# A change to a kernel

A Trainium2 kernel in raw Bass. Each change is traced through the code before it is run; then its result is given, and at the end why.

## The inputs

From the reference program:

~~~python
D_MODEL = 1024
BATCH = 1
SEQ = 512
DEPTH = 2
N_EVEN = (DEPTH + 1) // 2
N_ODD = DEPTH // 2
NORM_EPS = 1e-6
SSD_HEAD_DIM = 64
SSD_HEADS = 16
SSD_GROUPS = 2
SSD_HEADS_PER_GROUP = SSD_HEADS // SSD_GROUPS
SSD_STATE = 128
SSD_CHUNK = 128
CONV_WIDTH = 4
D_SSM = SSD_HEADS * SSD_HEAD_DIM
CONV_DIM = D_SSM + 2 * SSD_GROUPS * SSD_STATE
GLA_HEADS = 4
GLA_KEY_DIM = D_MODEL // 2
GLA_VAL_DIM = D_MODEL
GLA_HEAD_K = GLA_KEY_DIM // GLA_HEADS
GLA_HEAD_V = GLA_VAL_DIM // GLA_HEADS
GLA_GATE_RANK = 16
GLA_GATE_NORM = 16.0
GLA_CHUNK = 64
IN_SIZES = (D_SSM, CONV_DIM, SSD_HEADS, GLA_KEY_DIM, GLA_KEY_DIM, GLA_VAL_DIM, GLA_VAL_DIM, GLA_GATE_RANK)
IN_COLS = sum(IN_SIZES)
MIX_WIDTH = D_SSM + GLA_VAL_DIM
MLA_HEADS = 16
MLA_NOPE = 64
MLA_ROPE = 32
MLA_V = 64
MLA_Q_RANK = 384
MLA_KV_RANK = 256
ROPE_THETA = 10000.0
ATTN_BLOCK = 128
FFN_HIDDEN = -(-(8 * D_MODEL) // (3 * 256)) * 256
CHUNK = 64
N_MIXERS = 2
RET_HEADS = 4
RET_QK_DIM = 256
RET_V_DIM = 512
EPS = 1e-6
def setup_inputs(seed=0):
    out = dict(first_inputs(seed))
    for name, value in second_inputs(seed + 1).items():
        if name != "x":
            out[name + "_2"] = value
    return out
def setup_inputs(seed=0):
    import zlib
    import numpy as np
    out = dict(_drawn_inputs(seed))
    spreads = {}
    factors = {'ssd_norm': 3.488,
     'gla_norm': 5.521,
     'mix_norm_odd': 8.0,
     'q_lora_norm': 8.0,
     'kv_lora_norm': 8.0,
     'q_nope_norm': 8.0,
     'q_rope_norm': 8.0,
     'k_nope_norm': 8.0,
     'k_rope_norm': 8.0,
     'mix_norm_2': 3.027,
     'ffn_norm_2': 4.25,
     'ret_out_norm_2': 6.954,
     'sb_q_norm_2': 108.08,
     'sb_k_norm_2': 105.608}
    for name, (base, spread) in spreads.items():
        noise = np.random.default_rng([zlib.crc32(name.encode()), seed]).standard_normal(out[name].shape)
        drawn = base * np.exp(spread * noise) if base else spread * noise
        out[name] = jnp.asarray(drawn.astype(out[name].dtype))
    for name, factor in factors.items():
        out[name] = (out[name] * factor).astype(out[name].dtype)
    return out
~~~

## The kernel

This version passes the check below. Parts that the changes do not touch are left out, as marked.

~~~python
import itertools
from contextlib import ExitStack
import concourse.bass as bass
from concourse import mybir
ALU = mybir.AluOpType
ACT = mybir.ActivationFunctionType
F32 = mybir.dt.float32
F32R = mybir.dt.float32r
I32 = mybir.dt.int32
AX_X = mybir.AxisListType.X
P = 128
T = 512
TB = T // P
D = 1024
KD = D // P
EPS = 1e-6
CHUNK = 2048
HID = 2816
HALF = HID // P // 2
# ... lines 20 to 27 left out
LAYERS = ("ssd", "gla", "ffn0", "mla", "ffn1", "ret", "ffn2", "sb", "ffn3")
def constants():
    import numpy as np
    f = np.float32
    r = np.arange(P)
    c = {}
    c["ident"] = np.eye(P, dtype=f)
# ... lines 35 to 42 stand in the diff
    b = np.zeros((P, 96), f)
    b[:64, :64] = 1.0 / 64
    b[64:96, 64:96] = 1.0 / 32
    c["blk96"] = b
    rot = np.zeros((P, 96), f)
# ... lines 48 to 51 left out
    general = c
    t = np.arange(T)
    ssd = {"reset128": np.repeat((t % 128 != 0).astype(f)[None], P, 0)}
    gla = {"reset64": np.repeat((t % 64 != 0).astype(f)[None], P, 0)}
    pos = np.arange(T, dtype=f)
    inv = (f(1.0) / (f(10000.0) ** (np.arange(0, 32, 2, dtype=f) / f(32)))).astype(f)
    ang = (pos[None, :] * inv[:, None]).astype(f)
    cos = np.ones((P, T), f)
# ... lines 60 to 62 left out
    mla = {"mla_cos": cos, "mla_sin": sin}
    inv = (f(1.0) / (f(10000.0) ** (np.arange(0, 128, dtype=f) / f(128)))).astype(f)
    ang = (pos[None, :] * inv[:, None]).astype(f)
    ret = {"ret_cos": np.cos(ang).astype(f), "ret_sin": np.sin(ang).astype(f)}
    lg = np.log(1.0 - 2.0 ** (-5.0 - np.arange(RET_HEADS)))
# ... lines 68 to 74 stand in the diff
        at[name] = (n, a.shape[1])
        n += a.shape[1]
    return at, n
def block(w, rows, cols):
# ... lines 79 to 83 left out
    return np.concatenate(parts, axis=1)
def weight_chunks(i, layers):
    import numpy as np
    out = []
    def add(a):
# ... lines 89 to 213 left out
def build_program(nc, x_in, weights, general_in, param_in, phase_in, out, general_at, param_at, phase_at, layers):
# ... lines 215 to 219 left out
    with ExitStack() as stack:
        def sb(name, shape, dt=F32):
            return stack.enter_context(nc.sbuf_tensor(name, shape, dt))
        def sem(name):
            return stack.enter_context(nc.semaphore(name))
        x = sb("x", [P, KD, T])
        h_hi = sb("h_hi", [P, KD, T], F32R)
        h_lo = sb("h_lo", [P, KD, T], F32R)
        a_hi = sb("a_hi", [P, HALF, T], F32R)
        a_lo = sb("a_lo", [P, HALF, T], F32R)
        raw = sb("raw", [P, 2, CHUNK])
        w_hi = sb("w_hi", [P, 2, CHUNK], F32R)
# ... lines 232 to 236 left out
        ps = stack.enter_context(nc.psum_tensor("ps", [P, 8, T], F32))
        def const(name):
            at, n = general_at[name]
            return gen[:, at:at + n]
        def param(name, k=0, n=1):
            at, _ = param_at[name]
            return par[:, bass.ds(at + k, n)]
        used = [0]
        def take(n, **shape):
            at = used[0]
            used[0] += n
            assert used[0] <= scratch_len, (used[0], scratch_len)
            v = scr[:, at:at + n]
            if shape:
                names = " ".join(shape)
                v = v.rearrange(f"p ({names} rest) -> p {names} rest", **shape)
            return v
        ident, ones = const("ident"), const("ones")
        s_gen = sem("constants_loaded")
        s_phase = sem("phase_constants_loaded")
# ... lines 257 to 260 left out
        s_split = sem("chunk_split")
        s_used = sem("chunk_used")
# ... lines 263 to 269 left out
        s_res = sem("x_tile_updated")
        s_gate = sem("ffn_gate_scaled")
        s_silu = sem("ffn_silu_ready")
        s_ffn = sem("ffn_hidden_ready")
# ... lines 274 to 285 left out
        phase_order = [name for name in layers if name in phase_at]
# ... lines 287 to 307 left out
        def weight(slot, kb, ncols, k, c0, n, base=0):
            s = slice(base + k * ncols + c0, base + k * ncols + c0 + n)
            return w_hi[:, slot, s], w_lo[:, slot, s]
        def features(pe, out_ap, slot, ncols, c0, n, kb=KD, base=0, hi=h_hi, lo=h_lo, k0=0,
                     ready=None):
            return product(pe, out_ap, [(*weight(slot, kb, ncols, k, c0, n, base), hi[:, k0 + k, :], lo[:, k0 + k, :])
                                        for k in range(kb)], ready)
        def features2(pe, banks, slot, ready, hi=h_hi, lo=h_lo):
            for k in range(KD):
                pe.wait_ge(*ready[k])
                for half, bank in enumerate(banks):
                    wh, wl = weight(slot, KD, 256, k, half * P, P)
                    for i, (a, b) in enumerate(((wh, hi[:, k, :]), (wh, lo[:, k, :]), (wl, hi[:, k, :]))):
                        mm = pe.matmul(ps[:, bank, :], a, b, start=(k == 0 and i == 0), stop=(k == KD - 1 and i == 2))
            return mm
        def tokens(pe, out_ap, slot, ncols, c0, n, tb):
            s = slice(tb * P, (tb + 1) * P)
            terms = []
            for k in range(KD):
                wh, wl = weight(slot, KD, ncols, k, c0, n)
                terms.append((h_hi[:, k, s], h_lo[:, k, s], wh, wl))
            return product(pe, out_ap, terms)
        used[0] = 0
        norm_rstd = take(T)
        norm_tmp = take(4 * T, b=4)
        base_norm = used[0]
        norm_sq = scr[:, scratch_len - 8 * T:scratch_len].rearrange("p (k t) -> p k t", k=8)
        used[0] = 0
# ... lines 336 to 340 left out
        used[0] = base_norm
# ... lines 342 to 344 left out
        def phase_const(stage, name):
            at, n = phase_at[stage][name]
            return phase_buf[:, at:at + n]
        used[0] = 0
# ... lines 349 to 351 left out
        used[0] = base_norm + 512
# ... lines 353 to 381 left out
        s_conv, s_convo = sem("ssd_conv_summed"), sem("ssd_conv_out")
        s_bt, s_btok, s_cb, s_cbm = sem("ssd_b_turned"), sem("ssd_b_tokens"), sem("ssd_cb"), sem("ssd_cb_masked")
        s_bcur = sem("ssd_group_b")
        s_z = sem("ssd_z_silu")
# ... lines 386 to 388 left out
        s_y4, s_ysq, s_ysum, s_yr = sem("ssd_y_gated"), sem("ssd_y_square"), sem("ssd_y_mean"), sem("ssd_y_rstd")
        s_gcopy = sem("ssd_cur_released")
        used[0] = 0
# ... lines 392 to 397 left out
        used[0] = keep_gk
# ... lines 399 to 417 left out
        used[0] = base_norm + 1024
# ... lines 419 to 422 left out
        used[0] = base_norm + 1024
# ... lines 424 to 434 left out
        used[0] = 0
# ... lines 436 to 445 left out
        s_ms, s_mx, s_mp, s_mT, s_mpt = (sem("mla_scores"), sem("mla_max"), sem("mla_exp"),
# ... lines 447 to 449 left out
        used[0] = 0
# ... lines 451 to 454 left out
        used[0] = base_norm + 3072
# ... lines 456 to 459 left out
        RW = [T - kb * P for kb in range(TB)]
        RO = [sum(RW[:kb]) for kb in range(TB)]
# ... lines 462 to 464 left out
        s_rs, s_rp = sem("ret_scores"), sem("ret_scores_decayed")
        s_ro, s_rsq, s_rsum, s_rr, s_rdone = (sem("ret_o"), sem("ret_square"), sem("ret_square_summed"),
                                            sem("ret_rstd"), sem("ret_head_done"))
        r_oo = [r_q[:, 0, :], r_q[:, 1, :], r_k[:, 0, :], r_k[:, 1, :]]
# ... lines 469 to 492 stand in the diff
        def _(sp):
            sp.dma_start(x[:, :, :], x_in).then_inc(s_x, 16)
            for at, n_pairs, pair in chunk_runs(layers):
                with sp.Fori(at, at + n_pairs) as i:
                    for slot, width in enumerate(pair):
                        sp.wait_ge(s_split, 2 * i + slot + 1)
                        sp.dma_start(raw[:, slot, 0:width],
                                     weights[bass.ds(2 * i + slot, 1), :, 0:width].rearrange("a p n -> p (a n)"))\
                          .then_inc(s_raw[slot], 16)
            sp.wait_ge(s_res, 8 * n_res + 2)
            sp.dma_start(out, x[:, :, :]).then_inc(s_out, 16)
            sp.wait_ge(s_out, 16)
        def pieces(width):
            return [slice(at, min(at + T, width)) for at in range(0, width, T)]
        @block.gpsimd
        def _(pool):
            pool.sem_inc(s_split, 2)
            for at, n_pairs, pair in chunk_runs(layers):
                with pool.Fori(at, at + n_pairs) as i:
                    for slot, width in enumerate(pair):
                        pool.wait_ge(s_raw[slot], 16 * i + 16)
                        pool.wait_ge(s_used, 2 * i + slot + 1)
                        pool.sem_inc(s_begun, 1)
                        for piece in pieces(width):
                            ins = pool.tensor_copy(w_hi[:, slot, piece], raw[:, slot, piece])
                        ins.then_inc(s_hi, 1)
                        pool.wait_ge(s_hi, 2 * i + slot + 1)
                        for piece in pieces(width):
                            ins = pool.tensor_tensor(w_lo[:, slot, piece], raw[:, slot, piece],
                                                     w_hi[:, slot, piece].bitcast(F32), ALU.subtract)
                        ins.then_inc(s_split, 1)
        @block.tensor
        def _(pe):
            pe.sem_inc(s_used, 2)
# ... lines 527 to 534 left out
            def chunk_split(c):
                pe.wait_ge(s_split, c + 3)
            def h_ready(name):
                return {k: (s_h, 8 * norm_of[name] + k + 1) for k in range(KD)}
            def ffn(name):
                n = ffn_before[name]
                for half in range(2):
                    c0 = first_chunk[name] + 19 * half
                    u0 = HALF * (n + half)
                    def hidden(m, b, slot, ready=None):
                        chunk_split(c0 + m)
                        pe.wait_ge(s_ffn, u0 + m + 1)
                        if ready:
                            features2(pe, (b, 2 + b), slot, ready).then_inc(s_used, 1)
                            return
                        features(pe, ps[:, b, :], slot, 256, 0, P)
                        features(pe, ps[:, 2 + b, :], slot, 256, P, P).then_inc(s_used, 1)
# ... lines 552 to 557 left out
                    pe.wait_ge(s_ffn, u0 + HALF + 1)
# ... lines 559 to 573 left out
            def ssd(c0):
# ... lines 575 to 626 left out
                def mix(u, j):
                    ahead = j < 3
# ... lines 629 to 671 left out
                def proj_qk(hd):
                    chunk_split(c0 + 3 * hd)
                    pe.wait_ge(s_gqk, hd + 1)
                    features(pe, ps[:, 0, :], slot(hd, 0), 256, 0, P)
                    features(pe, ps[:, 1, :], slot(hd, 0), 256, P, P).then_inc(s_used, 1)
                def proj_v(hd, tb):
                    if tb == 0:
                        chunk_split(c0 + 3 * hd + 1)
                        pe.wait_ge(s_gv, hd + 1)
                    return tokens(pe, ps[:, 2 + tb // 2, (tb % 2) * 256:(tb % 2) * 256 + 256], slot(hd, 1), 256, 0, 256, tb)
# ... lines 682 to 743 left out
            def mla(c0):
# ... lines 745 to 753 left out
                for k in range(5):
                    bank = 6 if k < 3 else 7
# ... lines 756 to 759 left out
                def proj_q(u, j, e, ready=None):
                    if e == 0:
                        chunk_split(c0 + 3 + u)
                    features(pe, ps[b96, e, :], (c0 + 3 + j) % 2, 192, 96 * e, 96, kb=3,
                             ready=ready)
# ... lines 765 to 767 left out
                def proj_k(j):
                    product(pe, ps[:, 2, :], [(*kv_weights(j, k, 0), h_hi[:, 3 + k, :], h_lo[:, 3 + k, :])
                                              for k in range(2)])
                def proj_v(u, j):
                    pe.wait_ge(s_mv, u + 1)
                    for tb in range(TB):
                        s = slice(tb * P, (tb + 1) * P)
                        mm = product(pe, ps[:, 3, s], [(h_hi[:, 3 + k, s], h_lo[:, 3 + k, s], *kv_weights(j, k, P))
                                                       for k in range(2)])
                    mm.then_inc(s_used, 1)
                def means(u):
                    pe.wait_ge(s_mev, u + 1)
                    for e in range(2):
                        pe.matmul(ps[b96, e, :], const("blk96")[b96, :], m_sq[b96, e, :], start=True, stop=True)
                    pe.matmul(ps[:, 2, :], const("blk64"), m_sq[:, 2, :], start=True, stop=True).then_inc(s_mm, 1)
# ... lines 783 to 787 left out
                def scores(u, s):
                    e, qb = divmod(s, TB)
                    pe.wait_ge(s_mp, 8 * u + s + 1)
                    pe.matmul(ps[:, 4 + s % 2, 0:(qb + 1) * P], m_q[b96, e, qb * P:(qb + 1) * P],
                              m_k[b96, e, 0:(qb + 1) * P], start=True, stop=True).then_inc(s_ms, 1)
# ... lines 793 to 799 left out
                def weighted(u, e):
                    pe.wait_ge(s_mpt, 8 * u + 4 * e + 5)
                    if e == 0:
                        pe.wait_ge(s_mv, u + 2)
                        pe.wait_ge(s_mod, u + 1)
                    r = slice(64 * e, 64 * e + 64)
                    for qb in range(TB):
                        s = slice(qb * P, (qb + 1) * P)
                        for kb in range(qb + 1):
                            mm = pe.matmul(ps[:, 7, qb * P + 64 * e:qb * P + 64 * e + 64], m_pt[:, kb, s], m_v[:, kb, r],
                                           start=(kb == 0), stop=(kb == qb), skip_group_check=True)
                    mm.then_inc(s_mo, 1)
# ... lines 812 to 845 left out
                pe.matmul(ps[b96, 4, :], const("rot96")[b96, :], m_kx[b96, :], start=True, stop=True).then_inc(s_mkrot, 1)
# ... lines 847 to 856 left out
            def ret(c0, half):
                pe.wait_ge(s_res, 8 * (res_before["ret"] + half) + 2)
                def head(j):
# ... lines 860 to 864 left out
                    features2(pe, (0, 1), slot[0], h_ready("ret")).then_inc(s_used, 1)
# ... lines 866 to 868 left out
                    features(pe, ps[:, 3, :], slot[1], 256, P, P).then_inc(s_used, 1)
                    pe.wait_ge(s_rp, 4 * hd + 1)
                    pe.wait_ge(s_rsq, 4 * hd + 1)
                    for r in range(2):
# ... lines 873 to 876 left out
                        mm.then_inc(s_used, 1)
                    for r in range(2):
# ... lines 879 to 881 left out
                        features(pe, ps[:, 2 * r + 1, :], slot[4 + r], 256, P, P).then_inc(s_used, 1)
                    pe.wait_ge(s_rv, 2 * hd + 2)
                    for kb in range(TB):
                        if kb > 1:
                            pe.wait_ge(s_rp, 4 * hd + kb)
# ... lines 887 to 890 left out
                    def mean(v):
                        pe.wait_ge(s_rsq, 4 * hd + v + 2)
                        pe.matmul(ps[:, 3, :], ones, r_sq, start=(v == 0), stop=(v == 3)).then_inc(s_rsum, 1)
                    pe.wait_ge(s_rp, 4 * hd + 5)
                    pe.wait_ge(s_rg, 2 * hd + 3)
                    for v in range(4):
                        if v > 1:
                            pe.wait_ge(s_rsq, 4 * hd + v)
                        for kb in range(TB):
                            mm = pe.matmul(ps[:, 6 + v % 2, kb * P:T], r_v[:, kb, v * P:(v + 1) * P],
                                           r_p[:, RO[kb]:RO[kb] + RW[kb]], start=(kb == 0), stop=(kb == TB - 1),
                                           skip_group_check=True)
                        mm.then_inc(s_ro, 1)
                        if v:
                            mean(v - 1)
                    mean(3)
# ... lines 907 to 977 stand in the diff
            for name in layers:
                if has_norm(name) and not late_rstd(name):
                    norm(norm_of[name])
                if name.startswith("ffn"):
                    ffn(name)
                elif name == "ret":
                    for half in range(2):
                        c0 = first_chunk[name] + 16 * half
                        ret(c0, half)
                        residual(c0 + 12, res_before[name] + half, mix_before[name] + 8 * (half + 1))
                else:
                    {"ssd": ssd, "gla": gla, "mla": mla, "sb": stick}[name](first_chunk[name])
# ... lines 990 to 993 left out
        def _(act):
# ... lines 995 to 999 left out
            def settled():
                act.drain()
                return act
# ... lines 1003 to 1007 left out
            def load_phase(name):
                act.wait_ge(s_res, 8 * res_before[name] + 2)
                act.dma_start(phase_buf[:, 0:phase_len[name]], phase_in[name]).then_inc(s_phase, 16)
            def norm(name):
                n = norm_of[name]
                act.preload_act_table_set(LN_EXP)
                for k in range(KD):
                    act.wait_ge(s_res, 8 * (res_before[name] - 1) + k + 3 if res_before[name] else 2)
                    act.activation(norm_sq[:, k, :], x[:, k, :], ACT.Square).then_inc(s_sq, 1)
                    if late_rstd(name):
                        act.activation(h_hi[:, k, :], x[:, k, :], ACT.Copy, scale=param(gain_of[name], k)).then_inc(s_hh, 1)
# ... lines 1019 to 1024 left out
                for k in range(KD):
                    act.wait_ge(s_hn, 8 * early.index(name) + k + 1)
                    act.activation(h_hi[:, k, :], norm_tmp[:, k % 4, :], ACT.Copy).then_inc(s_hh, 1)
# ... lines 1028 to 1037 left out
            def wait_used(c):
                act.wait_ge(s_used, c + 3)
            def ssd(c0):
# ... lines 1041 to 1079 left out
            def gla(c0):
# ... lines 1081 to 1114 left out
            def mla(c0):
# ... lines 1116 to 1138 left out
                def rstds_exp():
                    settled().activation(m_r[0:96, 0:2, :], m_r[0:96, 0:2, :], ACT.Exp, scale=-0.5)
                    act.activation(m_r[:, 2, :], m_r[:, 2, :], ACT.Exp, scale=-0.5).then_inc(s_mr, 1)
                def v_copied(u):
                    act.wait_ge(s_mo, 2 * u + 1)
                    act.activation(m_v.rearrange("p t n -> p (t n)"), ps[:, 3, :], ACT.Copy).then_inc(s_mv, 1)
                def exps(u, s):
                    b, n = s % 2, (s % TB + 1) * P
                    act.wait_ge(s_mx, 8 * u + s + 1)
                    act.wait_ge(s_mT, 8 * u + s + 1)
                    act.activation(m_p[:, b, 0:n], ps[:, 4 + b, 0:n], ACT.Exp,
                                   bias=m_nb[:, b:b + 1], accum_out=m_rs[:, s // TB, s % TB:s % TB + 1]).then_inc(s_mp, 1)
                def copies(u, s):
# ... lines 1152 to 1154 left out
                    act.wait_ge(s_mT, 8 * u + s + 3)
# ... lines 1156 to 1182 left out
            def ret(c0, half):
                def head(j):
                    hd = 2 * half + j
                    c = c0 + 6 * j
                    for r in range(2):
                        act.drain()
                        wait_used(c + 2 + r)
                        act.activation(r_v[:, :, 256 * r:256 * r + 256],
                                       ps[:, 4 + 2 * r:6 + 2 * r, :].rearrange("p b (t n) -> p (b t) n", t=2),
                                       ACT.Copy).then_inc(s_rv, 1)
# ... lines 1193 to 1196 left out
                    for v in range(4):
                        act.wait_ge(s_ro, 4 * hd + v + 1)
                        act.wait_ge(s_rsum, 4 * hd + v + 1)
                        act.activation(r_sq, ps[:, 6 + v % 2, :], ACT.Square)
                        act.activation(r_oo[v], ps[:, 6 + v % 2, :], ACT.Copy).then_inc(s_rsq, 1)
                    act.drain()
                    act.wait_ge(s_rsum, 4 * hd + 5)
                    rstd(r_rstd, ps[:, 3, :], 1.0 / T).then_inc(s_rr, 1)
                with act.Fori(0, 2) as j:
# ... lines 1206 to 1249 stand in the diff
            for name in layers:
                if has_norm(name):
                    norm(name)
                else:
# ... lines 1254 to 1256 left out
                elif name == "ret":
                    for half in range(2):
                        ret(first_chunk[name] + 16 * half, half)
                else:
# ... lines 1261 to 1273 stand in the diff
            def wait_used(c):
                dve.wait_ge(s_used, c + 3)
            def settled():
                dve.drain()
                return dve
            def tile_of(buf, k):
                return buf[:, bass.ds(k, 1), :].rearrange("p a t -> p (a t)")
            def split(hi, lo, src):
# ... lines 1282 to 1284 left out
                return dve.tensor_tensor(lo, src, hi.bitcast(F32), ALU.subtract)
            def squares_added(n, k):
                dve.wait_ge(s_sq, 8 * n + k + 1)
                ins = settled().tensor_tensor(norm_sq[:, 0, :], norm_sq[:, 0, :], norm_sq[:, k, :], ALU.add)
                if k == KD - 3:
                    ins.then_inc(s_acc, 1)
            def gained_lo(name, k):
                dve.wait_ge(s_hh, 8 * norm_of[name] + k + 1)
                settled().scalar_tensor_tensor(h_lo[:, k, :], x[:, k, :], param(gain_of[name], k), h_hi[:, k, :].bitcast(F32),
                                               ALU.mult, ALU.subtract).then_inc(s_h, 1)
# ... lines 1295 to 1319 left out
            def ffn(name):
                for half in range(2):
                    c0 = first_chunk[name] + 19 * half
                    u0 = HALF * (ffn_before[name] + half)
                    def hidden(m, b):
# ... lines 1325 to 1333 left out
                        split(hi, lo, ffn_a).then_inc(s_ffn, 1)
# ... lines 1335 to 1356 left out
            def conv(bank, tile, n, slot):
# ... lines 1358 to 1361 left out
                for s in range(1, 4):
                    ins = settled().scalar_tensor_tensor(acc[:, s:], ps[:, bank, 0:T - s], w[3 - s], acc[:, s:],
                                                         ALU.mult, ALU.add)
                ins.then_inc(s_conv, 1)
            def ssd(c0):
# ... lines 1367 to 1371 left out
                settled().tensor_tensor_scan(d_cum[r, :], phase_const("ssd", "reset128")[r, :], d_t1[r, :], 0.0,
                                             ALU.mult, ALU.add).then_inc(s_cum, 1)
# ... lines 1374 to 1397 left out
                def segments(k):
                    dve.wait_ge(s_bc, k + 1)
                    for tb in range(TB):
                        s = slice(tb * P, (tb + 1) * P)
                        ins = dve.tensor_scalar(head_e[:, s], ps[:, 6, s], d_tok[:, 1, tb, bass.ds(k, 1)], 0.0,
# ... lines 1403 to 1413 left out
                def pair(g, u, j):
# ... lines 1415 to 1426 left out
                    for tb in range(1, TB - 1):
                        dve.drain()
                        for e in range(2):
                            s = slice(64 * e, 64 * e + 64)
                            ins = dve.scalar_tensor_tensor(prev[:, tb, s], prev[:, tb - 1, s],
# ... lines 1432 to 1462 left out
            def gla(c0):
# ... lines 1464 to 1473 left out
                    ins = dve.tensor_tensor_scan(g_cum[:, hh, :], phase_const("gla", "reset64"),
                                                 g_x[:, hh * T:(hh + 1) * T], 0.0, ALU.mult, ALU.add)
# ... lines 1476 to 1488 left out
                def mix(hd):
# ... lines 1490 to 1494 left out
                    for q in range(4):
                        dve.drain()
                        dve.wait_ge(s_gkv, 4 * hd + q + 1)
                        for c in range(2 * q, min(2 * q + 2, 7)):
# ... lines 1499 to 1501 left out
                            if c == 0:
                                ins = dve.tensor_copy(g_state[:, 1, :], kv)
                            else:
                                ins = dve.scalar_tensor_tensor(g_state[:, c + 1, :], g_state[:, c, :],
# ... lines 1506 to 1524 left out
            def mla(c0):
# ... lines 1526 to 1542 left out
                for e in range(2):
                    ins = dve.tensor_tensor(m_k[64:96, e, :], m_kx[64:96, :], m_csq[64:96, 3, :], ALU.add)
                ins.then_inc(s_mkdone, 1)
                def q_normed(u):
                    dve.drain()
                    dve.wait_ge(s_mr, u + 1)
                    for e in range(2):
                        ins = dve.scalar_tensor_tensor(m_raw[b96, e, :], m_raw[b96, e, :], m_qgain[b96, :],
# ... lines 1551 to 1571 left out
                def pair_scaled(u):
                    dve.drain()
                    dve.wait_ge(s_mp, 8 * u + 10)
# ... lines 1575 to 1581 left out
                def pair_out(u):
                    dve.drain()
                    dve.wait_ge(s_moT, u + 1)
                    dve.tensor_copy(m_of, ps[:, 7, :])
                    split(tile_of(a_hi, u), tile_of(a_lo, u), m_of).then_inc(s_mix, 1)
                    dve.drain().then_inc(s_mod, 1)
# ... lines 1588 to 1606 left out
            def ret(c0, half):
                if half == 0:
                    dve.wait_ge(s_phase, 16 * (phase_order.index("ret") + 1))
                cos, sin = phase_const("ret", "ret_cos"), phase_const("ret", "ret_sin")
                decay_at = phase_at["ret"]["decay0"][0]
                def head(j):
                    hd = 2 * half + j
                    c = c0 + 6 * j
                    for r, dst in enumerate((r_q, r_k)):
# ... lines 1616 to 1623 left out
                        dve.tensor_tensor(dst[:, 1, :], dst[:, 1, :], r_t[:, 1, :], ALU.add).then_inc(s_rq, 1)
                    for kb in range(TB):
                        dve.wait_ge(s_rs, 4 * hd + kb + 1)
                        dve.tensor_tensor(r_p[:, RO[kb]:RO[kb] + RW[kb]], ps[:, 4 + kb % 2, 0:RW[kb]],
                                          phase_buf[:, bass.ds(decay_at + T * hd, RW[kb])], ALU.mult).then_inc(s_rp, 1)
                    dve.wait_ge(s_rr, hd + 2)
                    dve.wait_ge(s_rg, 2 * hd + 3)
                    for v in range(4):
                        if v:
                            dve.drain()
                        dve.scalar_tensor_tensor(r_oo[v], r_oo[v], param("ret_norm", 4 * hd + v), r_rstd,
                                                 ALU.mult, ALU.mult)
                        settled().tensor_tensor(r_oo[v], r_oo[v], r_g[:, v, :], ALU.mult)
                        split(tile_of(a_hi, 4 * j + v), tile_of(a_lo, 4 * j + v), r_oo[v]).then_inc(s_mix, 1)
                    dve.drain().then_inc(s_rdone, 1)
                with dve.Fori(0, 2) as j:
# ... lines 1640 to 1680 stand in the diff
                    pair(i + 1, True, True)
                pair(7, True, False)
                pair_out(7)
            for name in layers:
# ... lines 1685 to 1688 left out
                elif name == "ret":
                    for half in range(2):
                        ret(first_chunk[name] + 16 * half, half)
                        residual(first_chunk[name] + 16 * half + 12, norm_after(name) if half else None)
                else:
                    {"ssd": ssd, "gla": gla, "mla": mla, "sb": stick}[name](first_chunk[name])
                    residual(first_chunk[name] + STAGE_CHUNKS[name] - 4, norm_after(name))
def kernel(**inputs):
    import numpy as np
    import concourse.bacc as bacc
# ... lines 1699 to 1705 stand in the diff
    param_at, _ = columns(params)
    phase_at = {k: columns(v)[0] for k, v in phases.items()}
    arrays = {
        "x_in": i["x"][0].reshape(T, KD, P).transpose(2, 1, 0),
        "weights": weight_chunks(i, LAYERS),
        "general": np.concatenate(list(general.values()), axis=1),
        "params": np.concatenate(list(params.values()), axis=1),
    }
    for k, v in phases.items():
# ... lines 1715 to 1717 left out
    ap = {k: nc.dram_tensor(k, a.shape, mybir.dt.from_np(a.dtype), kind="ExternalInput").ap() for k, a in arrays.items()}
# ... lines 1719 to 1723 left out
~~~

## The check

Each version is built for the chip and then run in the instruction-level simulator with its race detector on. The run must end, and the outputs must be finite and agree with the reference within bounds. A version can fail by a data race, a semaphore race, a deadlock, NaN or inf, wrong values, a read of memory that it has not written, or a refusal by the build. The simulator fills memory that was never written with NaN and refuses most reads of bytes that still belong to an earlier tile. The race detector takes semaphore waits and drains, with what follows from them, as order. Queue order serves between TensorE's matmuls and transposes, except in the row-tile case below; on another engine it does not order a compute instruction's write after an earlier compute instruction's read, whatever the distance. It also counts as data races, when nothing orders them, two engines on one PSUM bank and 32-partition quadrant, reads included; two matmuls from different row tiles of one tiling mode into one bank and quadrant; and two Pool instructions in which different Q7 cores both read or both write the same 16 partitions, the cores being counted from each operand's start partition. A wait on an engine's compute instruction covers its earlier compute instructions. Most reads of SBUF or PSUM bytes last written under another tensor's name are refused, padding included.

## Change 1, to the kernel above

~~~diff
--- before.py
+++ after.py
@@ -35,8 +35,6 @@
     c["ones"] = np.ones((P, P), f)
     c["blk64"] = (r[:, None] // 64 == r[None, :] // 64).astype(f)
     c["tri"] = (r[:, None] <= r[None, :]).astype(f)
-    c["strict"] = (r[:, None] < r[None, :]).astype(f)
-    c["later"] = (r[:, None] > r[None, :]).astype(f)
     c["lastrow"] = np.repeat((r == P - 1).astype(f)[:, None], P, 1)
     c["causal"] = np.where(r[None, :] <= r[:, None], 0.0, -1e38).astype(f)
     c["chunk64"] = ((r[:, None] <= r[None, :]) & (r[:, None] // 64 == r[None, :] // 64)).astype(f)
@@ -68,7 +66,9 @@
     i, j = t[None, :], r[:, None]
     for h in range(RET_HEADS):
         ret[f"decay{h}"] = np.where(i // 64 < j // 64, 0.0, np.exp(lg[h] * np.abs(i - j)) / 16.0).astype(f)
-    return general, ssd, gla, mla, ret
+    stick = {"sb_ident": np.eye(P, dtype=f), "sb_mask": np.where(r[:, None] < r[None, :], 0.0, -1e30).astype(f),
+             "sb_ones": np.full((P, P), -1.0, f), "sb_later": -(r[:, None] >= r[None, :]).astype(f)}
+    return general, ssd, gla, mla, ret, stick
 def columns(parts):
     at, n = {}, 0
     for name, a in parts.items():
@@ -469,24 +469,25 @@
         SBO = [0, 512, 1024, 896]
         SBW = [T - kb * P for kb in range(TB)]
         SBN = 1280
-        used[0] = base_norm
+        used[0] = base_norm + 512
         k_sq = take(2 * T, k=2)
         k_r = take(2 * T, k=2)
         k_q = take(T)
         k_k = take(T)
         k_vt = take(T)
         k_v = take(T)
-        k_l = take(SBN)
-        k_sp = take(SBN)
-        k_ls = take(SBN)
-        k_w = take(SBN)
+        k_l = take(2 * SBN, e=2)
         k_o = take(T)
         k_gain = take(1)
-        k_ps = ps[:, 3:6, :].rearrange("p b n -> p (b n)")
-        s_kev, s_kmean, s_kr, s_kqn = sem("sb_squares"), sem("sb_means"), sem("sb_rstd"), sem("sb_qk_normed")
-        s_kvt, s_kv = sem("sb_v_turned"), sem("sb_v_tokens")
-        s_kz, s_kl, s_ksp, s_klt, s_kt, s_kw, s_kwm = (sem("sb_z"), sem("sb_log"), sem("sb_softplus"), sem("sb_later"),
-                                                       sem("sb_log_weight"), sem("sb_exp"), sem("sb_weight"))
+        k_z = [ps[:, 3 * e:3 * e + 3, :].rearrange("p b n -> p (b n)") for e in range(2)]
+        k_hi, k_lo = [a[:, 8:11, :].rearrange("p k n -> p (k n)") for a in (a_hi, a_lo)]
+        k_ident, k_mask = k_hi[:, SBN:SBN + P], k_hi[:, SBN + P:SBN + 2 * P]
+        k_ones, k_later = k_lo[:, SBN:SBN + P], k_lo[:, SBN + P:SBN + 2 * P]
+        s_kpq, s_ksq, s_kraw, s_kmean = sem("sb_qk_products"), sem("sb_squares"), sem("sb_qk_copied"), sem("sb_means")
+        s_kln, s_kr, s_kqn = sem("sb_q_mean_read"), sem("sb_rstd"), sem("sb_qk_normed")
+        s_kvc, s_kvt, s_kv = sem("sb_v_copied"), sem("sb_v_turned"), sem("sb_v_tokens")
+        s_kz, s_kl, s_ksp, s_klt, s_kw = (sem("sb_z"), sem("sb_log"), sem("sb_softplus_split"), sem("sb_log_weight"),
+                                          sem("sb_weight"))
         s_ko, s_kod = sem("sb_o"), sem("sb_pair_done")
         block = stack.enter_context(nc.Block())
         @block.sync
@@ -907,71 +908,94 @@
                 with pe.Fori(0, 2) as j:
                     head(j)
             def stick(c0):
-                def proj_qk(u):
-                    chunk_split(c0 + 2 * u)
-                    pe.wait_ge(s_kqn, u + 1)
-                    features2(pe, (0, 1), c0 % 2, h_ready("sb")).then_inc(s_used, 1)
-                def proj_v(u):
-                    chunk_split(c0 + 2 * u + 1)
-                    features(pe, ps[:, 2, :], (c0 + 1) % 2, P, 0, P).then_inc(s_used, 1)
-                def scores(n, e):
-                    r = slice(64 * e, 64 * e + 64)
-                    pe.wait_ge(s_kt, n + 1)
-                    for kb in range(TB):
-                        mm = pe.matmul(k_ps[:, SBO[kb]:SBO[kb] + SBW[kb]], k_k[r, kb * P:(kb + 1) * P],
-                                       k_q[r, kb * P:T], start=True, stop=True)
-                    mm.then_inc(s_kz, 1)
-                def later_sums(n):
-                    pe.wait_ge(s_ksp, n + 1)
-                    for kb in range(TB):
-                        for k2 in range(kb, TB):
-                            mm = pe.matmul(k_ps[:, SBO[kb] + (k2 - kb) * P:SBO[kb] + SBW[kb]],
-                                           const("later") if k2 == kb else ones,
-                                           k_sp[:, SBO[k2]:SBO[k2] + SBW[k2]], start=(k2 == kb),
-                                           stop=(k2 == TB - 1), skip_group_check=True)
-                    mm.then_inc(s_klt, 1)
-                def weighted(n, e):
-                    pe.wait_ge(s_kwm, n + 1)
-                    for kb in range(TB):
-                        mm = pe.matmul(ps[64 * e:64 * e + 64, 7, kb * P:T], k_v[:, kb * P + 64 * e:kb * P + 64 * e + 64],
-                                       k_w[:, SBO[kb]:SBO[kb] + SBW[kb]], start=(kb == 0), stop=(kb == TB - 1),
-                                       skip_group_check=True)
-                    mm.then_inc(s_ko, 1)
-                def means(u):
-                    pe.wait_ge(s_kev, u + 1)
-                    for k, bank in enumerate((6, 2)):
-                        mm = pe.matmul(ps[:, bank, :], const("blk64"), k_sq[:, k, :], start=True, stop=True)
-                    mm.then_inc(s_kmean, 1)
-                def turn_v(u):
-                    pe.wait_ge(s_kr, u + 1)
+                halves = [slice(64 * e, 64 * e + 64) for e in range(2)]
+                kb_order = (0, 1, 3, 2)
+                def proj_q(w):
+                    chunk_split(c0 + 2 * w)
+                    pe.wait_ge(s_kv, w)
+                    features(pe, ps[:, 6, :], c0 % 2, 256, 0, P).then_inc(s_kpq, 1)
+                def proj_k(w):
+                    pe.wait_ge(s_kod, w)
+                    features(pe, ps[:, 7, :], c0 % 2, 256, P, P).then_inc(s_kpq, 1)
+                    pe.sem_inc(s_used, 1)
+                def means(w):
+                    for k in range(2):
+                        pe.wait_ge(s_ksq, 2 * w + k + 1)
+                        pe.wait_ge(s_kraw, 2 * w + k + 1)
+                        pe.matmul(ps[:, 6 + k, :], const("blk64"), k_sq[:, k, :], start=True, stop=True).then_inc(s_kmean, 1)
+                def proj_v(w, part):
+                    if part == 0:
+                        chunk_split(c0 + 2 * w + 1)
+                        pe.wait_ge(s_kln, w + 1)
+                    for k in range(4 * part, 4 * part + 4):
+                        wh, wl = weight((c0 + 1) % 2, KD, P, k, 0, P)
+                        for i, (a, b) in enumerate(((wh, h_hi[:, k, :]), (wh, h_lo[:, k, :]), (wl, h_hi[:, k, :]))):
+                            mm = pe.matmul(ps[:, 6, :], a, b, start=(k == 0 and i == 0), stop=(k == KD - 1 and i == 2))
+                    if part == 1:
+                        mm.then_inc(s_used, 1)
+                def turn_v(w):
+                    pe.wait_ge(s_kvc, w + 1)
                     for tb in range(TB):
                         s = slice(tb * P, (tb + 1) * P)
                         mm = pe.transpose(ps[:, 6, s], k_vt[:, s], ident)
                     mm.then_inc(s_kvt, 1)
+                def scores(u):
+                    pe.wait_ge(s_kqn, u + 1)
+                    for kb in kb_order:
+                        for e, r in enumerate(halves):
+                            if kb == 0:
+                                pe.wait_ge(s_kw, 2 * u + e + 1)
+                            pe.matmul(k_z[e][:, SBO[kb]:SBO[kb] + SBW[kb]], k_k[r, kb * P:(kb + 1) * P],
+                                      k_q[r, kb * P:T], start=(kb != 3), stop=False, skip_group_check=True)
+                    for e in range(2):
+                        for kb in kb_order:
+                            mm = pe.matmul(k_z[e][:, SBO[kb]:SBO[kb] + P], k_ident, k_mask, start=False, stop=True,
+                                           skip_group_check=True)
+                        mm.then_inc(s_kz, 1)
+                def later_sums(u, e):
+                    pe.wait_ge(s_ksp, 2 * u + e + 1)
+                    for kb in range(TB):
+                        for k2 in range(kb, TB):
+                            for a in (k_hi, k_lo):
+                                mm = pe.matmul(k_z[e][:, SBO[kb] + (k2 - kb) * P:SBO[kb] + SBW[kb]],
+                                               k_later if k2 == kb else k_ones, a[:, SBO[k2]:SBO[k2] + SBW[k2]],
+                                               start=False, stop=True, skip_group_check=True)
+                    mm.then_inc(s_klt, 1)
+                def weighted(u, ahead):
+                    pe.wait_ge(s_kv, u + 1)
+                    if ahead:
+                        pe.wait_ge(s_kr, u + 2)
+                    else:
+                        pe.wait_ge(s_kod, u + 1)
+                    pe.wait_ge(s_kw, 2 * u + 4)
+                    for kb in range(TB):
+                        for e, r in enumerate(halves):
+                            mm = pe.matmul(ps[r, 7, kb * P:T], k_v[:, kb * P + 64 * e:kb * P + 64 * e + 64],
+                                           k_l[:, e, SBO[kb]:SBO[kb] + SBW[kb]], start=(kb == 0), stop=(kb == TB - 1),
+                                           skip_group_check=True)
+                    mm.then_inc(s_ko, 1)
                 def pair(u, ahead):
-                    if ahead:
-                        proj_qk(u + 1)
-                    later_sums(2 * u)
-                    scores(2 * u + 1, 1)
-                    if ahead:
-                        proj_v(u + 1)
-                    pe.wait_ge(s_kv, u + 1)
-                    pe.wait_ge(s_kod, u + 1)
-                    weighted(2 * u, 0)
-                    if ahead:
+                    scores(u)
+                    if ahead:
+                        proj_q(u + 1)
+                        proj_k(u + 1)
                         means(u + 1)
-                    later_sums(2 * u + 1)
+                    later_sums(u, 0)
+                    if ahead:
+                        proj_v(u + 1, 0)
+                    later_sums(u, 1)
+                    if ahead:
+                        proj_v(u + 1, 1)
+                    weighted(u, ahead)
                     if ahead:
                         turn_v(u + 1)
-                        pe.wait_ge(s_kqn, u + 3)
-                        scores(2 * u + 2, 0)
-                    weighted(2 * u + 1, 1)
-                proj_qk(0)
-                proj_v(0)
+                chunk_split(c0)
+                features2(pe, (6, 7), c0 % 2, h_ready("sb")).then_inc(s_kpq, 2)
+                pe.sem_inc(s_used, 1)
                 means(0)
+                proj_v(0, 0)
+                proj_v(0, 1)
                 turn_v(0)
-                pe.wait_ge(s_kqn, 2)
-                scores(0, 0)
                 with pe.Fori(0, 7) as i:
                     pair(i, True)
                 pair(7, False)
@@ -1206,44 +1230,48 @@
                     head(j)
             def stick(c0):
                 act.preload_act_table_set(LN_EXP)
-                def squares(u):
-                    wait_used(c0 + 2 * u)
-                    act.activation(k_sq, ps[:, 0:2, :], ACT.Square)
-                def v_copied(u):
-                    wait_used(c0 + 2 * u + 1)
-                    act.activation(k_vt, ps[:, 2, :], ACT.Copy).then_inc(s_kev, 1)
-                def rstds(u):
-                    act.wait_ge(s_kmean, u + 1)
-                    act.activation(k_r[:, 0, :], ps[:, 6, :], ACT.Ln, scale=1.0 / 64, bias=EPS)
-                    act.activation(k_r[:, 1, :], ps[:, 2, :], ACT.Ln, scale=1.0 / 64, bias=EPS)
+                def squares(w):
+                    for k in range(2):
+                        act.wait_ge(s_kpq, 2 * w + k + 1)
+                        act.activation(k_sq[:, k, :], ps[:, 6 + k, :], ACT.Square).then_inc(s_ksq, 1)
+                def rstds(w):
+                    act.wait_ge(s_kmean, 2 * w + 1)
+                    act.activation(k_r[:, 0, :], ps[:, 6, :], ACT.Ln, scale=1.0 / 64, bias=EPS).then_inc(s_kln, 1)
+                    act.wait_ge(s_kmean, 2 * w + 2)
+                    act.activation(k_r[:, 1, :], ps[:, 7, :], ACT.Ln, scale=1.0 / 64, bias=EPS)
                     settled().activation(k_r, k_r, ACT.Exp, scale=-0.5).then_inc(s_kr, 1)
-                def v_tokens(u):
-                    act.wait_ge(s_kvt, u + 1)
-                    act.wait_ge(s_ko, 2 * u + 1)
+                def v_copied(w):
+                    wait_used(c0 + 2 * w + 1)
+                    act.activation(k_vt, ps[:, 6, :], ACT.Copy).then_inc(s_kvc, 1)
+                def v_tokens(w):
+                    act.wait_ge(s_kvt, w + 1)
+                    act.wait_ge(s_ko, w + 1)
                     act.activation(k_v, ps[:, 6, :], ACT.Copy).then_inc(s_kv, 1)
-                def logs(n):
-                    act.wait_ge(s_kz, n + 1)
-                    act.activation(k_l, k_ps[:, 0:SBN], ACT.Abs)
-                    settled().activation(k_l, k_l, ACT.Exp, scale=-1.0)
-                    settled().activation(k_l, k_l, ACT.Ln, bias=1.0).then_inc(s_kl, 1)
-                def weights_exp(n):
-                    act.wait_ge(s_kt, n + 2)
-                    act.wait_ge(s_ko, n + 1)
-                    act.activation(k_w, k_ls, ACT.Exp).then_inc(s_kw, 1)
+                def logs(u, e):
+                    if e == 0:
+                        act.wait_ge(s_ko, u + 1)
+                    act.wait_ge(s_kz, 2 * u + e + 1)
+                    act.activation(k_l[:, e, :], k_z[e][:, 0:SBN], ACT.Abs)
+                    settled().activation(k_l[:, e, :], k_l[:, e, :], ACT.Exp, scale=-1.0)
+                    settled().activation(k_l[:, e, :], k_l[:, e, :], ACT.Ln, bias=1.0).then_inc(s_kl, 1)
+                def weights_exp(u, e):
+                    act.wait_ge(s_klt, 2 * u + e + 2)
+                    act.activation(k_l[:, e, :], k_z[e][:, 0:SBN], ACT.Exp).then_inc(s_kw, 1)
                 def pair(u, ahead):
-                    logs(2 * u)
-                    v_tokens(u)
-                    weights_exp(2 * u)
+                    logs(u, 0)
+                    logs(u, 1)
                     if ahead:
                         squares(u + 1)
-                    logs(2 * u + 1)
+                        rstds(u + 1)
+                    weights_exp(u, 0)
+                    weights_exp(u, 1)
                     if ahead:
                         v_copied(u + 1)
-                        rstds(u + 1)
-                    weights_exp(2 * u + 1)
+                        v_tokens(u + 1)
                 squares(0)
+                rstds(0)
                 v_copied(0)
-                rstds(0)
+                v_tokens(0)
                 with act.Fori(0, 7) as i:
                     pair(i, True)
                 pair(7, False)
@@ -1261,13 +1289,13 @@
                     {"ssd": ssd, "gla": gla, "mla": mla, "sb": stick}[name](first_chunk[name])
         @block.vector
         def _(dve):
-            for s in (s_ffn, s_res, s_convo, s_z, s_y4, s_ysum, s_mp, s_mT):
+            for s in (s_ffn, s_res, s_kw, s_convo, s_z, s_y4, s_ysum, s_mp, s_mT):
                 dve.sem_inc(s, 2)
             for s in (s_xdt, s_prev, s_dec, s_y, s_gcopy,
                       s_gqk, s_gv, s_ggs, s_gr, s_goc, s_gdone,
                       s_mv, s_mod, s_mpt, s_mo,
                       s_rr, s_rg, s_rp, s_rsq, s_rsum, s_rdone,
-                      s_kqn, s_kt, s_kod, s_ko):
+                      s_klt, s_kod, s_ko):
                 dve.sem_inc(s, 1)
             dve.wait_ge(s_gen, 32)
             dve.wait_ge(s_x, 16)
@@ -1640,41 +1668,49 @@
                     head(j)
             def stick(c0):
                 settled().tensor_scalar(k_gain, param("sb_q"), 0.125, None, ALU.mult)
-                def diagonals(buf):
-                    for kb in range(TB):
-                        d = buf[:, SBO[kb]:SBO[kb] + P]
-                        ins = dve.tensor_tensor(d, d, const("strict"), ALU.mult)
-                    return ins
-                def qk_normed(u):
-                    dve.wait_ge(s_kr, u + 1)
-                    dve.scalar_tensor_tensor(k_q, ps[:, 0, :], k_gain, k_r[:, 0, :], ALU.mult, ALU.mult)
-                    dve.scalar_tensor_tensor(k_k, ps[:, 1, :], param("sb_k"), k_r[:, 1, :], ALU.mult, ALU.mult)\
+                dve.wait_ge(s_phase, 16 * (phase_order.index("sb") + 1))
+                for dst, name in ((k_ident, "sb_ident"), (k_mask, "sb_mask"), (k_ones, "sb_ones"), (k_later, "sb_later")):
+                    dve.tensor_copy(dst, phase_const("sb", name))
+                def raw(w, k, first=False):
+                    dve.wait_ge(s_kpq, 2 * w + k + 1)
+                    if k == 0 and not first:
+                        dve.wait_ge(s_kz, 2 * w)
+                    dve.tensor_copy((k_q, k_k)[k], ps[:, 6 + k, :]).then_inc(s_kraw, 1)
+                def qk_normed(w):
+                    dve.drain()
+                    dve.wait_ge(s_kr, w + 1)
+                    dve.scalar_tensor_tensor(k_q, k_q, k_gain, k_r[:, 0, :], ALU.mult, ALU.mult)
+                    dve.scalar_tensor_tensor(k_k, k_k, param("sb_k"), k_r[:, 1, :], ALU.mult, ALU.mult)\
                         .then_inc(s_kqn, 1)
+                def softplus(u, e):
+                    dve.wait_ge(s_kl, 2 * u + e + 1)
+                    dve.scalar_tensor_tensor(k_l[:, e, :], k_z[e][:, 0:SBN], 0.0, k_l[:, e, :], ALU.max, ALU.add)
+                def softplus_split(u, e):
+                    dve.drain()
+                    dve.wait_ge(s_klt, 2 * u + e + 1)
+                    dve.tensor_copy(k_hi[:, 0:SBN], k_l[:, e, :])
+                    settled().tensor_tensor(k_lo[:, 0:SBN], k_l[:, e, :], k_hi[:, 0:SBN].bitcast(F32), ALU.subtract)\
+                        .then_inc(s_ksp, 1)
                 def pair_out(u):
                     dve.drain()
-                    dve.wait_ge(s_ko, 2 * u + 3)
-                    dve.tensor_copy(k_o, ps[:, 7, :])
+                    dve.wait_ge(s_ko, u + 2)
+                    dve.tensor_copy(k_o, ps[:, 7, :]).then_inc(s_kod, 1)
                     split(tile_of(a_hi, u), tile_of(a_lo, u), k_o).then_inc(s_mix, 1)
-                    dve.drain().then_inc(s_kod, 1)
                 def pair(u, last_out, ahead):
-                    for e in range(2):
-                        n = 2 * u + e
-                        dve.drain()
-                        dve.wait_ge(s_kl, n + 1)
-                        dve.scalar_tensor_tensor(k_ls, k_ps[:, 0:SBN], 0.0, k_l, ALU.min, ALU.subtract)
-                        dve.scalar_tensor_tensor(k_sp, k_ps[:, 0:SBN], 0.0, k_l, ALU.max, ALU.add)
-                        dve.drain()
-                        diagonals(k_sp).then_inc(s_ksp, 1)
-                        if e == 0 and last_out:
-                            pair_out(u - 1)
-                        if e == 1 and ahead:
-                            qk_normed(u + 1)
-                        dve.drain()
-                        dve.wait_ge(s_klt, n + 1)
-                        dve.tensor_tensor(k_ls, k_ls, k_ps[:, 0:SBN], ALU.subtract).then_inc(s_kt, 1)
-                        dve.wait_ge(s_kw, n + 1)
-                        diagonals(k_w).then_inc(s_kwm, 1)
-                dve.drain()
+                    if last_out:
+                        pair_out(u - 1)
+                    softplus(u, 0)
+                    softplus_split(u, 0)
+                    if ahead:
+                        raw(u + 1, 0)
+                    softplus(u, 1)
+                    if ahead:
+                        raw(u + 1, 1)
+                    softplus_split(u, 1)
+                    if ahead:
+                        qk_normed(u + 1)
+                raw(0, 0, True)
+                raw(0, 1, True)
                 qk_normed(0)
                 pair(0, False, True)
                 with dve.Fori(0, 6) as i:
@@ -1699,7 +1735,7 @@
     from concourse.bass_utils import run_bass_kernel_spmd as run
     i = {k: np.asarray(v) for k, v in inputs.items()}
     general, *phases = constants()
-    phases = dict(zip(("ssd", "gla", "mla", "ret"), phases))
+    phases = dict(zip(("ssd", "gla", "mla", "ret", "sb"), phases))
     phases = {k: v for k, v in phases.items() if k in LAYERS}
     params = vector_params(i)
     general_at, _ = columns(general)
~~~

### Trace

1. The diff, hunk by hunk.
 - `constants`: `strict` and `later` leave `general`. A new phase dict `stick` holds `sb_ident`, `sb_mask`, `sb_ones`, `sb_later`.
 - Allocations: base becomes `base_norm + 512`; `k_l` is `[P, 2, 1280]`; `k_sp`, `k_ls`, `k_w` go. `k_z[0]` is banks 0-2 and `k_z[1]` is banks 3-5. `k_hi`/`k_lo` are tiles 8-10 of `a_hi`/`a_lo`. The semaphores are new.
 - PE `stick`: q, k, v go through banks 6 and 7; the mask and the later sums accumulate into `k_z`; `s_used` is partly raised by `pe.sem_inc`.
 - ACT `stick`: squares, rstds, logs and exps, reading banks 6, 7 and `k_z`.
 - DVE presets: `s_kw` 2, `s_klt` 1; `s_kqn` and `s_kt` lose theirs.
 - DVE `stick`: phase constants copied, `raw` copies, `softplus`, `softplus_split`, `pair_out`.
 - `kernel`: the phase name `"sb"` is added.

2. Do the scores and masks leave right bits? `SBO = [0, 512, 1024, 896]`, widths 512, 384, 256, 128, order 0, 1, 3, 2.
 - kb=1 starts bank 1 and clears its bits. kb=3, `start=(kb != 3)` False, writes columns 896-1023 with clear bits, so it overwrites. kb=2 starts bank 2.
 - The PSUM page of the Trainium skill states that a matmul without `first_mm` adds where the bit is set, so the mask adds -1e30 on the diagonal blocks.
 - Row tiles 0 and 64 write different banks (0-2 against 3-5), so no row-tile clash arises there.

3. Is the arithmetic right? For a masked entry, Abs gives 1e30, Exp(-1e30) is 0, Ln(1) is 0, and max(z,0)+0 is 0, so it adds nothing to the sums. `sb_later` is -(r >= c), so z - sp(z) - the later sp is formed, which equals min(z,0) - l - later. For kb=1, k2=3 the target is 512+256=768 to 896, inside block 1. The final Exp of about -1e30 is 0. The values agree.

4. Do the counts close?
 - `s_kw`: scores u=0 waits 1 and 2, preset 2. u=3 waits 7 and 8, and 2+6=8 come from pairs 0-2. `weighted(7)` waits 18 = 2+16.
 - `s_klt`: `softplus_split(0,0)` waits 1 (preset); `weights_exp(0,0)` waits 2; at u=7, e=1 it waits 17 = 1+16.
 - `s_ko`: `logs(0,0)` waits 1 (preset), `v_tokens(1)` waits 2 after `weighted(0)`, `pair_out(7)` waits 9.
 - `s_kod`: `proj_k(1)` waits 1 (preset), `weighted(7)` waits 8, after `pair_out(6)`.
 - `s_kv`: `proj_q(1)` waits 1, after `v_tokens(0)`.
 No cycle shows: `raw(u+1, 0)` waits `s_kz` 2u+2, which precedes `proj_q(u+1)` on PE.

5. Could `k_l`, `k_hi` or `k_q` be overwritten early? `logs(u, 0)` waits `s_ko` u+1, so `weighted(u-1)` has read `k_l`. `softplus_split` waits `s_klt` for the previous later sums. `raw` with k=0 waits `s_kz` 2w, after both halves of the previous scores; k=1 follows that wait. `pair_out` writes tile u ≤ 7 of `a_hi`, below tile 8. These close.

6. Is `pe.sem_inc(s_used, 1)` after `proj_k` a completion signal? It follows `features(...).then_inc(s_kpq, 1)`, and Pool overwrites the weight slot on `s_used`. The PSUM page of the Trainium skill warns that a sequencer-only increment can fire while a matmul is in flight. The check states that a wait on an engine's compute instruction covers its earlier compute instructions; whether `sem_inc` counts is not shown. This remains possible, not certain.

7. Who reads banks 6 and 7 after the projection? On ACT, `squares(w)`: `act.wait_ge(s_kpq, 2 * w + k + 1)`, then `act.activation(k_sq[:, k, :], ps[:, 6 + k, :], ACT.Square).then_inc(s_ksq, 1)`. On DVE, `raw(w, k)`: `dve.wait_ge(s_kpq, 2 * w + k + 1)`, then `dve.tensor_copy((k_q, k_k)[k], ps[:, 6 + k, :]).then_inc(s_kraw, 1)`. Is one ordered behind the other?
 - w=0: PE raises `s_kpq` by 2 at the end of `features2`. ACT passes its wait of 1 and reads bank 6. DVE, through `raw(0, 0, True)`, passes the same wait of 1 and reads bank 6, all 128 partitions. `s_ksq` and `s_kraw` are waited on only by PE, in `means`. ACT does not wait on `s_kraw`, and DVE does not wait on `s_ksq`.
 - w=0, k=1: both wait for 2 and read bank 7. ACT could be in bank 7 while DVE is in it as well.
 - Middle, u=3, w=4: `raw(4, 0)` waits `s_kpq` 9 and `s_kz` 8; `squares(4)` waits `s_kpq` 9. `raw(4, 0)` follows `softplus_split(3, 0)`, while `squares(4)` follows `logs(3, 1)`. Neither chain contains the other read. `raw(4, 1)` follows `softplus(3, 1)`, which waits `logs(3, 1)`, yet `squares(4)` comes after those logs on ACT.
 - The last, w=7 inside pair 6, has the same shape.
 The removed code kept them apart: DVE's `qk_normed` read banks 0 and 1 only after `s_kr`, which ACT raised after its squares. That wait no longer precedes the DVE read. The PSUM page states that a ScalarE read and a VectorE read of one bank and quadrant raise a collision, reads included, and the check counts it as a race.

8. Remaining PSUM sharing, briefly. `means` rewrites each bank after both `s_ksq` and `s_kraw`. `later_sums` waits `s_ksp`, which follows DVE's softplus read and, through `s_kl`, ACT's Abs. `proj_v` waits `s_kln`, and `weighted` waits `s_kr` u+2. DVE's softplus read of `k_z[e]` follows `s_kl`. Those are ordered.

9. Weighing. Counts, bits and values close. The `sem_inc` of step 6 is only possible. The pair in step 7 is unordered on every trip, first at w=0 before any score is formed, and no line closes it. The forecast is a data race by a PSUM bank conflict between ACT's Square and DVE's `raw` copy in bank 6.

Verdict before the run: it fails with a data race (chance of passing: 6 in 100).

### Result

The version failed with a data race.

~~~text
RaceCondition: Single-core race (core 0)
WRITE(w_hi) without proper synchronization with prior op READ(w_hi) which is PE instruction #10023, but this WRITE is only synchronized with PE instructions through #10021.
Prior Instruction I-7266 :  PE Matmult out=[dt.float32@ps_set+3072:[[4096, 128], [1, 512]]] in=[dt.float32r@h_lo_set:[[4096, 128], [1, 512]], dt.float32r@w_hi_set:[[4096, 128], [1, 128]]] start_tensor_calc=False stop_tensor_calc=False tile_size=(128, 128) tile_position=(0, 0) 
Current Instruction I-1368 :  PL TensorCopy out=[dt.float32r@w_hi_set:[[4096, 128], [1, 512]]] in=[dt.float32@raw_set:[[4096, 128], [1, 512]]] 
~~~

## Trying a fix

Step 6 found it: PE read #10023 of `w_hi` into bank 6 (3072 / 512) fits `features2`, whose bare `pe.sem_inc(s_used, 1)` orders Pool's write only through #10021. `proj_k` repeats it; each increment needs completed products. Step 7's bank clash needs `raw` behind `s_ksq`.

~~~diff
--- before.py
+++ after.py
@@ -918,4 +918,5 @@
                     pe.wait_ge(s_kod, w)
                     features(pe, ps[:, 7, :], c0 % 2, 256, P, P).then_inc(s_kpq, 1)
+                    pe.wait_ge(s_kpq, 2 * w + 2)
                     pe.sem_inc(s_used, 1)
                 def means(w):
@@ -992,4 +993,5 @@
                 chunk_split(c0)
                 features2(pe, (6, 7), c0 % 2, h_ready("sb")).then_inc(s_kpq, 2)
+                pe.wait_ge(s_kpq, 2)
                 pe.sem_inc(s_used, 1)
                 means(0)
@@ -1673,5 +1675,5 @@
                     dve.tensor_copy(dst, phase_const("sb", name))
                 def raw(w, k, first=False):
-                    dve.wait_ge(s_kpq, 2 * w + k + 1)
+                    dve.wait_ge(s_ksq, 2 * w + k + 1)
                     if k == 0 and not first:
                         dve.wait_ge(s_kz, 2 * w)
~~~

PE now raises `s_used` only after `s_kpq` shows both products complete, at 2 and then 2w+2. DVE copies each bank after its Square, which itself waited for the product. Squares need only earlier logs and products, so no cycle appears: `raw(u+1, 0)` precedes `softplus(u, 1)`, but ACT's squares do not wait for that. The remaining risk is another fault hidden so far, in the scratch total or in omitted lines. Chance of passing: 77 in 100.

The patched version passed the check.

The pass confirms that the two waits on `s_kpq` cure the slot release; it was not run on a chip. The `s_ksq` hunk was not tested alone, so step 7's clash is not proven as a reported race. Given up is the overlap of `raw` with Square in one bank. "Squares need only earlier logs and products" leaves out that `proj_k` waits on `s_kod`, raised by DVE's `pair_out`. Attributing the read to `features2` remains an inference: `proj_q` also multiplies the same weight slot into bank 6, and its slot is released by the bare increment in `proj_k`.

## Why change 1 failed

The deciding rule is in the PSUM page of the Trainium skill: a sequencer increment can fire while a matmul is in flight, so it is no completion signal by itself. Before the change, `.then_inc(s_used, 1)` stood on the q/k product. On a chip Pool could overwrite weights that matmuls still need. For banks 6 and 7 the rule is that two engines must not be in one bank and quadrant at once, reads included; before the change the q and k products lay in banks 0 and 1, and `s_kr` kept DVE's reads of them behind ACT's squares.

The trace in hindsight. Right outcome, by another cause. Step 6 quoted the deciding line and the PSUM rule, but left it open: "This remains possible, not certain."; the message shows that `sem_inc` did not cover the matmul. Step 9 repeats it: "The `sem_inc` of step 6 is only possible."; a bare `sem_inc` of this kind is the reported fault. Step 1 also says "The semaphores are new.", but `s_kmean`, `s_kr`, `s_kz` and others stand in the removed lines too.

Step 7's bank conflict is not what stopped the run, but it follows from the printed lines: `squares` waits only on `s_kpq` before it reads bank 6 or 7, `raw` waits on `s_kpq` and, in the loop at k=0, on `s_kz`, and neither waits on the other's read. The patched version lacks it, since `raw` waits on `s_ksq`. Whether the checker would report it with the slot release alone mended was not run.

To carry over. When a change moves a buffer's release from a matmul's `then_inc` to a bare `pe.sem_inc`, check that something holds the increment or the overwrite until those matmuls are complete: a drain on PE, or a wait, direct or through other engines, on a semaphore raised by the last of those matmuls or by a later one.
